# A change to a kernel

A Trainium2 kernel in raw Bass. Each change is traced through the code before it is run; then its result is given, and at the end why.

## The inputs

From the reference program:

~~~python
D_MODEL = 1024
BATCH = 1
SEQ = 512
DEPTH = 2
SSM_EXPAND = 2
SSM_D_INNER = SSM_EXPAND * D_MODEL
SSM_HEAD_DIM = 64
SSM_HEADS = SSM_D_INNER // SSM_HEAD_DIM
SSM_GROUPS = 4
SSM_STATE = 128
SSM_CONV = 4
SSM_CHUNK = 128
SSM_CONV_DIM = SSM_D_INNER + 2 * SSM_GROUPS * SSM_STATE
DIFF_HEADS = 8
DIFF_HEAD_DIM = 64
DIFF_QK_WIDTH = DIFF_HEADS * 2 * DIFF_HEAD_DIM
DIFF_V_WIDTH = DIFF_HEADS * 2 * DIFF_HEAD_DIM
ATTN_BLOCK = 128
ROPE_THETA = 10000.0
D_FF = 4 * D_MODEL
N_ADA = 6
EPS = 1e-5
IN_PROJ_WIDTHS = (SSM_D_INNER, SSM_CONV_DIM, SSM_HEADS, DIFF_QK_WIDTH, DIFF_QK_WIDTH, DIFF_V_WIDTH, D_MODEL, D_MODEL)
IN_PROJ_WIDTH = sum(IN_PROJ_WIDTHS)
kernel_name = "hybrid_ssd_diffattn_gated_block"
_drawn_inputs = setup_inputs
def setup_inputs(seed: int = 0) -> dict:
    key = jax.random.key(seed)
    ks = jax.random.split(key, 32)
    f32 = jnp.float32
    L = DEPTH
    def nrm(k, shape, scale):
        return jax.random.normal(k, shape, f32) * scale
    u_dt = jax.random.uniform(ks[10], (L, SSM_HEADS), f32)
    dt0 = jnp.exp(u_dt * (math.log(0.1) - math.log(0.001)) + math.log(0.001))
    dt_bias = dt0 + jnp.log(-jnp.expm1(-dt0))
    a0 = jax.random.uniform(ks[11], (L, SSM_HEADS), f32, 1.0, 16.0)
    return {
        "x": nrm(ks[0], (BATCH, SEQ, D_MODEL), 1.0),
        "c": nrm(ks[1], (BATCH, D_MODEL), 1.0),
        "w_ada": nrm(ks[2], (L, D_MODEL, N_ADA * D_MODEL), 0.5 * D_MODEL ** -0.5),
        "b_ada": nrm(ks[3], (L, N_ADA * D_MODEL), 0.02),
        "norm1_g": 1.0 + nrm(ks[4], (L, D_MODEL), 0.05),
        "w_in": nrm(ks[5], (L, D_MODEL, IN_PROJ_WIDTH), D_MODEL ** -0.5),
        "conv_w": nrm(ks[6], (L, SSM_CONV, SSM_CONV_DIM), SSM_CONV ** -0.5),
        "conv_b": nrm(ks[7], (L, SSM_CONV_DIM), 0.02),
        "dt_bias": dt_bias,
        "a_log": jnp.log(a0),
        "d_skip": 1.0 + nrm(ks[12], (L, SSM_HEADS), 0.1),
        "ssm_norm_g": 1.0 + nrm(ks[13], (L, SSM_D_INNER), 0.05),
        "lam_q1": nrm(ks[14], (L, DIFF_HEAD_DIM), 0.1),
        "lam_k1": nrm(ks[15], (L, DIFF_HEAD_DIM), 0.1),
        "lam_q2": nrm(ks[16], (L, DIFF_HEAD_DIM), 0.1),
        "lam_k2": nrm(ks[17], (L, DIFF_HEAD_DIM), 0.1),
        "subln_g": 1.0 + nrm(ks[18], (L, 2 * DIFF_HEAD_DIM), 0.05),
        "w_ssm_out": nrm(ks[19], (L, SSM_D_INNER, D_MODEL), SSM_D_INNER ** -0.5),
        "w_attn_out": nrm(ks[20], (L, DIFF_V_WIDTH, D_MODEL), DIFF_V_WIDTH ** -0.5),
        "w_out": nrm(ks[21], (L, D_MODEL, D_MODEL), D_MODEL ** -0.5),
        "norm2_g": 1.0 + nrm(ks[22], (L, D_MODEL), 0.05),
        "w_ff1": nrm(ks[23], (L, D_MODEL, D_FF), D_MODEL ** -0.5),
        "w_ff2": nrm(ks[24], (L, D_FF, D_MODEL), D_FF ** -0.5),
        "final_g": 1.0 + nrm(ks[25], (D_MODEL,), 0.05),
    }
def setup_inputs(seed=0):
    import zlib
    import numpy as np
    out = dict(_drawn_inputs(seed))
    spreads = {}
    factors = {'norm1_g': 2.825,
     'conv_b': 8.0,
     'd_skip': 22.428,
     'ssm_norm_g': 4.93,
     'lam_q1': 3.178,
     'lam_k1': 3.831,
     'lam_q2': 3.069,
     'lam_k2': 4.256,
     'subln_g': 6.879}
    for name, (base, spread) in spreads.items():
        noise = np.random.default_rng([zlib.crc32(name.encode()), seed]).standard_normal(out[name].shape)
        drawn = base * np.exp(spread * noise) if base else spread * noise
        out[name] = __import__('jax').numpy.asarray(drawn.astype(out[name].dtype))
    for name, factor in factors.items():
        out[name] = (out[name] * factor).astype(out[name].dtype)
    return out
~~~

## The kernel

This version passes the check below. Parts that the changes do not touch are left out, as marked.

~~~python
from contextlib import ExitStack
import numpy as np
import concourse.bass as bass
from concourse import mybir
F32 = mybir.dt.float32
F32R = mybir.dt.float32r
ALU = mybir.AluOpType
ACT = mybir.ActivationFunctionType
AX_X = mybir.AxisListType.X
P = 128
DEPTH, D, S = 2, 1024, 512
KB = D // P
TB = S // P
DI = 2 * D
GROUPS, STATE, HD = 4, 128, 64
HEADS = DI // HD
# ... lines 17 to 20 left out
CONV = 4
CONV_BLOCKS = (DI + 2 * GROUPS * STATE) // P
EPS = 1e-5
UW = 256
N_C, N_Z, N_O, N_Q, N_AT, N_AO, N_WO, N_FF = 12, 8, 8, 3, 17, 4, 4, 32
# ... lines 26 to 28 left out
U_AT = U_Q + N_Q
U_AO = U_AT + N_AT
U_WO = U_AO + N_AO
U_FF = U_WO + N_WO
UNITS = U_FF + N_FF
# ... lines 34 to 66 left out
EARLY = [(0, m) for m in range(8, 18, 2)]
LATE = [(0, m) for m in range(18, 24)] + [(1, m) for m in range(ADA)]
N_FIRST, N_EARLY, N_LATE = len(FIRST), len(EARLY), len(LATE)
N_LATE_AO = 2
SEGS = 3
# ... lines 72 to 86 left out
NPAR = C_OML + 1
K_C, K_FG, K_ID = 0, KB, 2 * KB
# ... lines 89 to 95 stand in the diff
    g, r = divmod(tick, HG)
    if not 0 <= tick < T_POST or (r == 6 and g + 1 == GROUPS):
# ... lines 98 to 139 left out
TOTAL, BASE = {}, {}
# ... lines 141 to 143 left out
        TOTAL[_name] = TOTAL.get(_name, 0) + _rounds * _n
PER = {phase: signals for phase, _, signals in PHASES}
class Step:
    def __init__(self, layer, phase, i=0):
        self.layer, self.phase, self.i, self.seen = layer, phase, i, {}
    def __call__(self, name):
        k = self.seen.get(name, 0)
        self.seen[name] = k + 1
        return self.at(name, k)
    def at(self, name, k):
        per = PER[self.phase][name]
        base = BASE[self.phase, name]
        return self.layer * TOTAL[name] + base + self.i * per + k
    def end(self):
        for name, k in self.seen.items():
            assert k == PER[self.phase][name], (self.phase, name, k)
def build(nc, stream, dtw, params, consts, ropes, xT, xsave, out):
    ctx = ExitStack()
    with ctx:
        at = [nc.sbuf_base + (-nc.sbuf_base) % 32]
# ... lines 164 to 175 left out
        w_hi = place("w_hi", [P, 2, KB, UW], F32R, r_hi)
        w_lo = place("w_lo", [P, 2, KB, UW], F32R, r_lo)
        h_hi = place("h_hi", [P, KB, S], F32R, region(K16))
        h_lo = place("h_lo", [P, KB, S], F32R, region(K16))
        r_op = region(2 * K16)
        op_hi = place("op_hi", [P, KB, S], F32R, r_op)
        op_lo = place("op_lo", [P, KB, S], F32R, r_op + K16)
# ... lines 183 to 190 left out
        pre = place("pre", [P, 2, S], F32, r_op)
# ... lines 192 to 207 left out
        dtw_hi = place("dtw_hi", [P, KB, P], F32R, r_g + 10 * T2)
        dtw_lo = place("dtw_lo", [P, KB, P], F32R, r_g + 12 * T2)
# ... lines 210 to 231 left out
        y_out = place("y_out", [P, KB, S], F32, r_g + K16)
# ... lines 233 to 237 left out
        sq = place("sq", [P, 2, S], F32, r_z)
        ss = place("ss", [P, S], F32, r_z + 2 * T2)
        rope_cos = place("rope_cos", [P, S], F32, r_z)
        rope_sin = place("rope_sin", [P, S], F32, r_z + T2)
        def small(name, cols, dt=F32, rows=P):
            return place(name, [rows, cols], dt, region(cols * 4))
        con = small("con", NCON)
        par = small("par", NPAR)
        ident = con[:, K_ID:K_ID + P]
        first = small("first", 2 + 2 * KB)
        ones, cact = first[:, 0:2], first[:, 2:2 + 2 * KB]
        g1h = small("g1h", KB)
        ada = small("ada", 6 * KB)
        ada_v = ada[:, :].rearrange("p (a k) -> p a k", a=6)
        cw = small("cw", (CONV + 1) * CONV_BLOCKS)
        amul = small("amul", 2 * KB)
# ... lines 254 to 266 left out
        gb = [ps(f"gemm{b}") for b in range(4)]
        ab = [ps(f"aux{b}") for b in range(4)]
        def sem(name):
            return ctx.enter_context(nc.semaphore(name))
        raw_in = [[sem(f"raw_in{s}{h}") for h in range(2)] for s in range(2)]
        hi_ready, lo_ready = sem("hi_ready"), sem("lo_ready")
        gemm_done = sem("gemm_done")
        bank_free = [sem("bank_free0"), sem("bank_free1")]
        aux_full = [sem(f"aux_full{b}") for b in range(4)]
        aux_free = [sem(f"aux_free{b}") for b in range(4)]
        first_in = [sem(f"first_in{n}") for n in range(N_FIRST)]
        pe_in = [sem(f"pe_in{n}") for n in range(len(FIRST_PE))]
        early_in = [sem(f"early_in{n}") for n in range(EARLY_BUFS)]
        late_in = [sem("late_in0"), sem("late_in1")]
        ada_step, ada_out = sem("ada_step"), sem("ada_out")
        ada_full, ada_read = sem("ada_full"), sem("ada_read")
        con_in, par_in, dtw_in, x_in = sem("con_in"), sem("par_in"), sem("dtw_in"), sem("x_in")
        x_saved, x_back, rope_in, out_done = sem("x_saved"), sem("x_back"), sem("rope_in"), sem("out_done")
        ready = sem("ready")
        c_tanh = sem("c_tanh")
# ... lines 287 to 295 stand in the diff
            return total_at(l, "mid", name, k)
        def full_at(l, key):
            b, k = BANK_OF[key]
            return mid_at(l, f"bank{b}", k) + 1
        def done_at(l, n, half=1):
            return (l * UNITS + n) * 2 + (half + 1 + DONE_CREDIT)
        def lo_at(l, n, half):
            return (l * UNITS + n) * 2 + (half + 1)
        def raw_at(l, n):
            return (l * UNITS_H + n // 2 + 1) * 32
        def freed_at(l, n):
# ... lines 307 to 313 left out
        def sp_program(sp):
# ... lines 315 to 328 left out
            def unit(l, n):
                for half in range(2):
                    if l * UNITS + n >= 2:
                        sp.wait_ge(lo_ready, lo_at(l, n - 2, half))
                    load(l, n, half)
# ... lines 334 to 357 left out
            for l in range(DEPTH):
# ... lines 359 to 385 left out
                for n in range(U_FF, UNITS):
# ... lines 387 to 391 left out
                    if l == 0 and N_LATE_AO <= m < N_LATE:
                        sp.wait_ge(ada_step, step_at(N_FIRST + N_EARLY + m - 2))
                        piece(ada_late[m % 2], *LATE[m], late_in[m % 2])
# ... lines 395 to 403 stand in the diff
            pe.sem_inc(gemm_done, DONE_CREDIT)
            pe.wait_ge(con_in, 16)
            pe.wait_ge(ready, 1)
            def aux(step, b):
                pe.wait_ge(aux_free[b], step(f"bank{b}") + AUX_CREDIT)
                return ab[b]
# ... lines 410 to 415 left out
            def open_half(l, n, half):
                pe.wait_ge(lo_ready, lo_at(l, n, half))
                if half == 0:
                    pe.wait_ge(bank_free[n % 2], freed_at(l, n) - 2)
            def unit_rows(slot, k, hi, lo):
                for j in range(2):
                    o = gb[2 * slot + j][:]
                    cols = slice(j * P, (j + 1) * P)
                    mm(o, w_hi[:, slot, k, cols], hi[:, k, :], start=k == 0, stop=False)
                    mm(o, w_hi[:, slot, k, cols], lo[:, k, :], start=False, stop=False)
# ... lines 426 to 439 stand in the diff
                toks = slice(t * P, (t + 1) * P)
                for k in range(half * KB // 2, (half + 1) * KB // 2):
                    mm(o, h_hi[:, k, toks], w_hi[:, slot, k, :], start=k == 0 and t % 2 == 0, stop=False, skip_group_check=True)
                    mm(o, h_lo[:, k, toks], w_hi[:, slot, k, :], start=False, stop=False, skip_group_check=True)
                    last = mm(o, h_hi[:, k, toks], w_lo[:, slot, k, :], start=False, stop=k == KB - 1, skip_group_check=True)
                if t == TB - 1:
# ... lines 446 to 459 stand in the diff
                    if ready_k:
                        ready_k(k)
                    unit_rows(slot, k, hi, lo)
                    if k == KB // 2 - 1 and between:
                        between()
            def ada_piece(where, bank, c):
                for j in range(2):
                    for k in range(KB):
                        last = mm(bank[:, c + j:c + j + 1], where[:, k, j * P:(j + 1) * P], cact[:, k:k + 1],
                                  start=k == 0, stop=k == KB - 1)
                return last
            def ada_column(n, acc, bank, c, width=2, ways=2):
                pe.wait_ge(ada_step, step_at(n))
                for j in range(width):
                    last = mm(bank[:, c + j:c + j + 1], acc[:, n % ways, j * P:(j + 1) * P], ones[:, 0:1], start=True, stop=True)
                last.then_inc(ada_out, 1)
            def transposes(bank, source, rows=P, cols=P, n=TB):
# ... lines 477 to 514 stand in the diff
                        last = nc.tensor.transpose(b[:, t * HEADS:(t + 1) * HEADS], dt_x[:, t * P:(t + 1) * P],
                                                   ident[0:HEADS, 0:HEADS])
                    last.then_inc(aux_full[3], 1)
                def sums_of_dt():
                    b = aux(st, 2)
                    pe.wait_ge(S_["dt_v"], st.at("dt_v", 0) + 1)
                    for t in range(TB):
                        last = mm(b[0:HEADS, t * P:(t + 1) * P], tok[:, t, 0:HEADS], con[:, K_TRI:K_TRI + P],
                                  start=True, stop=True)
                    last.then_inc(aux_full[2], 1)
                def dt_to_tokens():
                    b = aux(st, 3)
                    pe.wait_ge(S_["dt_v"], st.at("dt_v", 1) + 1)
                    for t in range(TB):
                        last = nc.tensor.transpose(b[:, t * P:t * P + 2 * HEADS], dt_rows[:, t * P:(t + 1) * P],
                                                   ident[0:2 * HEADS, 0:2 * HEADS])
                    last.then_inc(aux_full[3], 1)
                def mid_part(p):
                    n, k = divmod(p, KB)
                    if k % (KB // 2) == 0:
                        open_half(l, n, k // (KB // 2))
                    if U_Z <= n < U_O or n == U_Q + 2 or (U_AT <= n < U_AO and AT_UNITS[n - U_AT][0] == "v"):
                        unit_tokens(n % 2, k)
                    elif U_O <= n < U_Q:
                        pair = (n - U_O) // 4
                        if n in (U_O, U_O + 4):
                            pe.wait_ge(S_["y_lo"], mid_at(l, "y_lo", 8 * pair + k) + 1)
                        unit_rows(n % 2, k, y_hi[pair], y_lo[pair])
                    else:
                        unit_rows(n % 2, k, h_hi, h_lo)
                def fill(first, count):
                    for p in range(first, first + count):
                        mid_part(p)
# ... lines 548 to 562 stand in the diff
                    if r % 2 == 0:
# ... lines 564 to 567 left out
                    for t in range(TB):
                        last = mm(b[:, t * P + (r % 2) * HD:t * P + (r % 2 + 1) * HD], seg[:, r % SEGS, t, :],
# ... lines 570 to 688 left out
                def late(n):
                    if l == 0 and 0 <= n < N_LATE:
                        layer, m = LATE[n]
                        bank, c = (ab[3], 2 * m) if layer else (ab[2], 2 * n)
                        ada_column(N_FIRST + N_EARLY + n, late_acc, bank, c)
                        if n == ADA_G2 or n == N_LATE - 1:
                            pe.drain().then_inc(ada_full, 1)
                for u in range(N_AO):
                    def turned(k):
                        pe.wait_ge(S_["o_lo"], mid_at(l, "o_lo", k) + 1)
                    if l == 0 and u == 2:
                        pe.wait_ge(aux_free[2], full_at(l, ("o", AH - 1)) + AUX_CREDIT)
                    unit(l, U_AO + u, op_hi, op_lo, turned if u == 0 else None, lambda: late(u - 2))
                pe.drain().then_inc(ada_full, 1)
# ... lines 703 to 734 stand in the diff
                convert(l, n, 1)
            def full(l, key):
                b = BANK_OF[key][0]
                act.wait_ge(aux_full[b], full_at(l, key))
# ... lines 739 to 756 stand in the diff
            def lambdas(step):
                act.wait_ge(S_["lam"], step.at("lam", 0) + 1)
                A(lams[:, 2:4], lams[:, 0:2], ACT.Exp)
                A(a_neg[0:HEADS, 0:1], par[0:HEADS, C_ALOG:C_ALOG + 1], ACT.Exp).then_inc(S_["lam"], 1)
            act.wait_ge(con_in, 16)
# ... lines 762 to 768 stand in the diff
                    dtw_high(l)
# ... lines 770 to 780 stand in the diff
                A(dt_x[:], b[0:HEADS, :], ACT.Identity, bias=par[0:HEADS, C_DTB:C_DTB + 1]).then_inc(aux_free[2], 1)
                act.drain().then_inc(S_["dt_a"], 1)
                def exp_of_dt():
                    act.wait_ge(aux_full[3], st.at("bank3", 0) + 1)
# ... lines 785 to 981 left out
                convert_unit(l, U_AO + 2 + N_AO - 1)
# ... lines 983 to 991 stand in the diff
                    last_round = i == 3
                    for u in range(8):
                        if u < 6 or not last_round:
                            convert_unit(l, U_FF + i * 8 + u + 2)
                        if last_round and u == 6 and l + 1 < DEPTH:
                            dtw_high(l + 1)
                        if last_round and u == 7 and l + 1 < DEPTH:
# ... lines 999 to 1005 stand in the diff
                                c = 2 * (u % 2) + j
                                act.wait_ge(S_["u_lo"], sf.at("u_lo", 2 * u + j - 4) + (1 + U_CREDIT))
# ... lines 1008 to 1013 stand in the diff
            def full(step, b):
                dve.wait_ge(aux_full[b], step(f"bank{b}") + 1)
                return ab[b]
# ... lines 1017 to 1024 left out
            settle = dve.drain
            v.memset(ones[:], 1.0)
            v.memset(half[:], -0.5)
            dve.sem_inc(S_["layer"], LAYER_CREDIT)
# ... lines 1029 to 1032 left out
            dve.sem_inc(S_["xb"], X_CREDIT)
# ... lines 1034 to 1037 left out
            dve.sem_inc(S_["rope"], ROPE_CREDIT)
            dve.sem_inc(S_["gt_used"], GT_CREDIT)
            dve.wait_ge(c_tanh, 1)
            TS(cact[:, 0:KB], con[:, K_C:K_C + KB], 0.5, None, ALU.mult)
# ... lines 1042 to 1061 stand in the diff
                for k in range(KB):
                    if k == 0:
                        if n >= ways:
                            dve.wait_ge(ada_out, n - 1 + OUT_CREDIT)
# ... lines 1066 to 1070 left out
            def take_ada(nth, l, bank, c, first, last):
                dve.wait_ge(ada_full, nth)
                dve.wait_ge(par_in, (l + 1) * 16)
                TT(ada[:, first:last], bank[:, c:c + last - first], par[:, C_BADA + first:C_BADA + last], ALU.add)
                dve.drain().then_inc(ada_read, 1)
            def scales(m):
                scale_at, norm_at = ((1, C_N1), (4, C_N2))[m]
# ... lines 1078 to 1098 stand in the diff
                lv = par[:, C_LAM:C_LAM + 4 * AD].rearrange("p (a b n) -> p a b n", a=2, b=2)
                TT(lamw[:].rearrange("p (a n) -> p a n", a=2), lv[:, :, 0, :], lv[:, :, 1, :], ALU.mult)
# ... lines 1101 to 1103 left out
            def dtw_low(step):
                dve.wait_ge(S_["dtw"], step.at("dtw", 0) + 1)
                TT(dtw_lo[:], dtw_raw[:], dtw_hi[:].bitcast(F32), ALU.subtract).then_inc(S_["dtw"], 1)
            for l in range(DEPTH):
# ... lines 1108 to 1127 stand in the diff
                settle()
                TT(lams[:, 0:1], lams[:, 1:2], par[:, C_LI:C_LI + 1], ALU.subtract)
                def steps_of_dt():
                    dve.wait_ge(S_["dt_a"], st.at("dt_a", 1) + 1)
# ... lines 1132 to 1382 left out
                def late(n):
                    if l == 0 and n < N_LATE:
                        ada_piece(N_FIRST + N_EARLY + n, ada_late[n % 2], (late_in[n % 2], (n // 2 + 1) * 16), late_acc)
                dve.wait_ge(bank_free[(U_AO - 1) % 2], freed_at(l, U_AO - 1))
                for u in range(N_AO):
# ... lines 1388 to 1395 left out
                    for k in range(2 * u, 2 * u + 2):
                        dve.wait_ge(S_["mix_hi"], st("mix_hi") + 1)
                        TT(h_lo[:, k], mix[:, k], h_hi[:, k].bitcast(F32), ALU.subtract).then_inc(S_["mix_lo"], 1)
                    if u < N_LATE_AO:
                        late(u)
                if l == 0:
# ... lines 1402 to 1416 stand in the diff
                    for u in range(4):
                        for j in range(2):
# ... lines 1419 to 1429 left out
                    for u in range(4):
                        if i == 3 and u == 3 and l + 1 < DEPTH:
                            take_ada(5, l + 1, ab[3], 0, 0, 5 * KB)
                            TS(g1h[:], ada_v[:, 2, :], 0.5, None, ALU.mult)
                            scales(0)
# ... lines 1435 to 1443 stand in the diff
                                dve.drain().then_inc(S_["xb"], 1)
                        if i == 3:
# ... lines 1446 to 1464 stand in the diff
                for q in range(2 * half, 2 * half + 2):
                    ks = slice(2 * q, 2 * q + 2)
# ... lines 1467 to 1473 left out
            for l in range(DEPTH):
# ... lines 1475 to 1522 left out
                for part in HALVES_AT[T_END]:
# ... lines 1524 to 1533 stand in the diff
        @block.sync
        def _(sp):
# ... lines 1536 to 1560 left out
    parts = [_units(a["w_ada"][l]), _units(bc), _units(xs), _units(gs), _units(ga)]
# ... lines 1562 to 1589 left out
    con = np.zeros((P, NCON), np.float32)
# ... lines 1591 to 1606 left out
    con, ropes = _consts(a)
# ... lines 1608 to 1623 left out
~~~

## The check

Each version is built for the chip and then run in the instruction-level simulator with its race detector on. The run must end, and the outputs must be finite and agree with the reference within bounds. A version can fail by a data race, a semaphore race, a deadlock, NaN or inf, wrong values, a read of memory that it has not written, or a refusal by the build. The simulator fills memory that was never written with NaN and refuses most reads of bytes that still belong to an earlier tile. The race detector takes semaphore waits and drains, with what follows from them, as order. Queue order serves between TensorE's matmuls and transposes, except in the row-tile case below; on another engine it does not order a compute instruction's write after an earlier compute instruction's read, whatever the distance. It also counts as data races, when nothing orders them, two engines on one PSUM bank and 32-partition quadrant, reads included; two matmuls from different row tiles of one tiling mode into one bank and quadrant; and two Pool instructions in which different Q7 cores both read or both write the same 16 partitions, the cores being counted from each operand's start partition. A wait on an engine's compute instruction covers its earlier compute instructions. Most reads of SBUF or PSUM bytes last written under another tensor's name are refused, padding included.

## Change 1, to the kernel above

~~~diff
--- before.py
+++ after.py
@@ -89,7 +89,9 @@
 K_TRI, K_NEG = K_ID + P, K_ID + 2 * P
 K_SEL = K_NEG + P
 NCON = K_SEL + HEADS
-NORM = {"sq": 8, "sq_used": 8, "ss": 1, "ms": 1, "rs": 1, "xb": 8, "pre": 8, "h_hi": 8, "h_lo": 8, "bank0": 1, "bank1": 1}
+NORM = {"sq": 10, "sq_used": 10, "ss": 2, "ms": 2, "rs": 2, "xb": 10, "pre": 16, "h_hi": 16, "h_lo": 16, "bank0": 3, "bank1": 1}
+SIDES = [slice(0, S // 2), slice(S // 2, S)]
+X_PARTS = [(k, slice(0, S)) for k in range(KB - 2)] + [(k, side) for side in SIDES for k in (KB - 2, KB - 1)]
 PAIRS = AH // 2
 ATT = [(pair, h, j) for pair in range(PAIRS) for h in range(2) for j in range(TB)]
 def step_at_tick(tick):
@@ -287,9 +289,9 @@
         rows_out, seg_in = sem("rows_out"), [sem(f"seg_in{n}") for n in range(SEGS)]
         S_ = {name: sem("s_" + name) for name in TOTAL if not name.startswith("bank")}
         LO_CREDIT, DONE_CREDIT, BANK_CREDIT, AUX_CREDIT, LAYER_CREDIT = 0, 4, 2, 1, 1
-        SILU_CREDIT, U_CREDIT, ROPE_CREDIT, Z_CREDIT, OUT_CREDIT, X_CREDIT = 4, 4, 2, 1, 2, KB
+        SILU_CREDIT, U_CREDIT, ROPE_CREDIT, Z_CREDIT, OUT_CREDIT, X_CREDIT = 4, 4, 2, 1, 2, len(X_PARTS)
         GT_CREDIT = 2
-        COLUMN_UNITS = (U_WO + N_WO - 1, UNITS - 1)
+        SPLIT_UNITS = (U_WO + N_WO - 1, UNITS - 1)
         def total_at(l, phase, name, k):
             return l * TOTAL[name] + (BASE[phase, name] + k)
         def mid_at(l, name, k):
@@ -395,9 +397,10 @@
                 if l + 1 < DEPTH:
                     sp.wait_ge(S_["u_lo"], total_at(l, "ff", "u_lo", 4 * 8 + U_CREDIT))
                     load_dtw(l + 1)
-            for k in range(KB):
-                sp.wait_ge(S_["pre"], DEPTH * TOTAL["pre"] + k + 1)
-                sp.dma_start(out[:, k], y_out[:, k]).then_inc(out_done, 16)
+            for side in range(2):
+                for k in range(0, KB, 2):
+                    sp.wait_ge(S_["pre"], DEPTH * TOTAL["pre"] + side * KB + k + 2)
+                    sp.dma_start(out[:, k:k + 2, SIDES[side]], y_out[:, k:k + 2, SIDES[side]]).then_inc(out_done, 16)
             sp.wait_ge(out_done, KB * 16)
         def pe_program(pe):
             mm = nc.tensor.matmul
@@ -426,14 +429,35 @@
                     last = mm(o, w_lo[:, slot, k, cols], hi[:, k, :], start=False, stop=k == KB - 1)
                 if k in (KB // 2 - 1, KB - 1):
                     last.then_inc(gemm_done, 1)
-            def unit_column(slot, j, hi, lo):
-                o = gb[2 * slot + j][:]
-                cols = slice(j * P, (j + 1) * P)
-                for k in range(KB):
-                    mm(o, w_hi[:, slot, k, cols], hi[:, k, :], start=k == 0, stop=False)
-                    mm(o, w_hi[:, slot, k, cols], lo[:, k, :], start=False, stop=False)
-                    last = mm(o, w_lo[:, slot, k, cols], hi[:, k, :], start=False, stop=k == KB - 1)
-                last.then_inc(gemm_done, 1)
+            def unit_side(slot, k, side, hi, lo):
+                cols = SIDES[side]
+                for j in range(2):
+                    o = gb[2 * slot + j][:, cols]
+                    ws = slice(j * P, (j + 1) * P)
+                    mm(o, w_hi[:, slot, k, ws], hi[:, k, cols], start=k == 0, stop=False)
+                    mm(o, w_hi[:, slot, k, ws], lo[:, k, cols], start=False, stop=False)
+                    last = mm(o, w_lo[:, slot, k, ws], hi[:, k, cols], start=False, stop=k == KB - 1)
+                if side and k in (KB // 2 - 1, KB - 1):
+                    last.then_inc(gemm_done, 1)
+            def unit_split(l, n, hi, lo, step):
+                slot = n % 2
+                open_half(l, n, 0)
+                open_half(l, n, 1)
+                for side in range(2):
+                    cols = SIDES[side]
+                    for j in range(2):
+                        o = gb[2 * slot + side][:, SIDES[j]]
+                        ws = slice(j * P, (j + 1) * P)
+                        for k in range(KB):
+                            if side and k == KB // 2 + 1:
+                                if j == 0:
+                                    norm_sum(step, 0)
+                                else:
+                                    norm_spread(step, 0)
+                            mm(o, w_hi[:, slot, k, ws], hi[:, k, cols], start=k == 0, stop=False)
+                            mm(o, w_hi[:, slot, k, ws], lo[:, k, cols], start=False, stop=False)
+                            last = mm(o, w_lo[:, slot, k, ws], hi[:, k, cols], start=False, stop=k == KB - 1)
+                    last.then_inc(gemm_done, 1)
             def unit_tokens(slot, part):
                 half, t = divmod(part, TB)
                 o = gb[2 * slot + t // 2][:, (t % 2) * UW:(t % 2 + 1) * UW]
@@ -446,14 +470,6 @@
                     last.then_inc(gemm_done, 1)
             def unit(l, n, hi, lo, ready_k=None, between=None):
                 slot = n % 2
-                if n in COLUMN_UNITS:
-                    open_half(l, n, 0)
-                    open_half(l, n, 1)
-                    unit_column(slot, 0, hi, lo)
-                    if between:
-                        between()
-                    unit_column(slot, 1, hi, lo)
-                    return
                 for k in range(KB):
                     if k % (KB // 2) == 0:
                         open_half(l, n, k // (KB // 2))
@@ -477,38 +493,41 @@
                 for t in range(n):
                     last = nc.tensor.transpose(bank[0:cols, t * P:t * P + rows], source(t), ident[0:rows, 0:rows])
                 return last
-            def norm_sum(step):
-                pe.wait_ge(S_["ss"], step("ss") + 1)
-                b = aux(step, 0)
-                for t in range(TB):
-                    last = mm(b[:, t:t + 1], ss[:, t * P:(t + 1) * P], ones[:, 0:1], start=True, stop=True)
+            def norm_sum(step, side, read=True):
+                pe.wait_ge(S_["ss"], step.at("ss", side) + 1)
+                pe.wait_ge(aux_free[0], step.at("bank0", side if read else 0) + AUX_CREDIT)
+                for t in range(2 * side, 2 * side + 2):
+                    last = mm(ab[0][:, t:t + 1], ss[:, t * P:(t + 1) * P], ones[:, 0:1], start=True, stop=True)
                 last.then_inc(aux_full[0], 1)
-            def norm_spread(step):
-                pe.wait_ge(S_["rs"], step("rs") + 1)
-                b = aux(step, 1)
-                for t in range(TB):
-                    last = mm(b[:, t * P:(t + 1) * P], rs[:, t:t + 1].broadcast_to([P, P]), ident, start=True, stop=True)
-                last.then_inc(aux_full[1], 1)
+            def norm_spread(step, side):
+                pe.wait_ge(S_["rs"], step.at("rs", side) + 1)
+                if side:
+                    pe.wait_ge(aux_free[0], step.at("bank0", 2) + AUX_CREDIT)
+                else:
+                    pe.wait_ge(aux_free[1], step.at("bank1", 0) + AUX_CREDIT)
+                b = 1 - side
+                for t in range(2 * side, 2 * side + 2):
+                    last = mm(ab[b][:, t * P:(t + 1) * P], rs[:, t:t + 1].broadcast_to([P, P]), ident, start=True, stop=True)
+                last.then_inc(aux_full[b], 1)
             for l in range(DEPTH):
                 st = Step(l, "start")
-                if l:
-                    norm_sum(st)
-                    norm_spread(st)
                 if l == 0:
                     for n in range(2):
                         pe.wait_ge(pe_in[n], 16)
                         ada_piece(ada_pe[n], ab[3], 2 * FIRST_PE[n][1])
                     ada_column(0, ada_acc, ab[3], 2 * FIRST[0][1], 2, N_FIRST)
-                    norm_sum(st)
+                    norm_sum(st, 0)
+                    norm_sum(st, 1, False)
                     pe.wait_ge(pe_in[2], 16)
                     ada_piece(ada_pe[2], ab[3], 2 * FIRST_PE[2][1])
-                    norm_spread(st)
+                    norm_spread(st, 0)
+                    norm_spread(st, 1)
                     for n in range(1, N_FIRST):
                         ada_column(n, ada_acc, ab[3], 2 * FIRST[n][1], 2, N_FIRST)
                     pe.drain().then_inc(ada_full, 1)
-                else:
-                    pe.wait_ge(ada_read, 6)
                 def x_to_tokens():
+                    if l:
+                        pe.wait_ge(ada_read, 6)
                     b = aux(st, 3)
                     pe.wait_ge(S_["dt_a"], st.at("dt_a", 0) + 1)
                     for t in range(TB):
@@ -548,15 +567,22 @@
                     return first + count
                 b = aux(st, 2)
                 pe.wait_ge(S_["dtw"], st.at("dtw", 1) + 1)
-                for k in range(KB):
-                    pe.wait_ge(S_["h_lo"], st.at("h_lo", k) + 1)
-                    mm(b[:], dtw_hi[:, k, :], h_hi[:, k, :], start=k == 0, stop=False)
-                    mm(b[:], dtw_hi[:, k, :], h_lo[:, k, :], start=False, stop=False)
-                    last = mm(b[:], dtw_lo[:, k, :], h_hi[:, k, :], start=False, stop=k == KB - 1)
-                    if k < KB - 1:
-                        mid_part(k)
-                last.then_inc(aux_full[2], 1)
-                mid_part(KB - 1)
+                for side in range(2):
+                    cols = SIDES[side]
+                    for k in range(KB):
+                        if l and side == 0 and k == KB // 2 + 1:
+                            norm_sum(st, 1)
+                        pe.wait_ge(S_["h_lo"], st.at("h_lo", side * KB + k) + 1)
+                        mm(b[:, cols], dtw_hi[:, k, :], h_hi[:, k, cols], start=k == 0, stop=False)
+                        mm(b[:, cols], dtw_hi[:, k, :], h_lo[:, k, cols], start=False, stop=False)
+                        last = mm(b[:, cols], dtw_lo[:, k, :], h_hi[:, k, cols], start=False, stop=k == KB - 1)
+                        if side and k == KB - 1:
+                            last.then_inc(aux_full[2], 1)
+                        if side == 0 and k % (KB // 2) == 0:
+                            open_half(l, 0, k // (KB // 2))
+                        unit_side(0, k, side, h_hi, h_lo)
+                    if l and side == 0:
+                        norm_spread(st, 1)
                 def diagonal(r):
                     g = r // HG
                     b = ab[1]
@@ -703,32 +729,44 @@
                 for u in range(N_WO):
                     def mixed(k):
                         pe.wait_ge(S_["mix_lo"], st("mix_lo") + 1)
-                    unit(l, U_WO + u, h_hi, h_lo, mixed if u == 0 else None)
-                norm_sum(st)
-                norm_spread(st)
+                    if u < N_WO - 1:
+                        unit(l, U_WO + u, h_hi, h_lo, mixed if u == 0 else None)
+                unit_split(l, U_WO + N_WO - 1, h_hi, h_lo, st)
+                for side in range(2):
+                    for u in range(2):
+                        for k in range(KB):
+                            if side == 0 and k % (KB // 2) == 0:
+                                open_half(l, U_FF + u, k // (KB // 2))
+                            if u == 0:
+                                if side == 0 and k == KB // 2 + 1:
+                                    norm_sum(st, 1)
+                                pe.wait_ge(S_["h_lo"], st.at("h_lo", side * KB + k) + 1)
+                            unit_side(u, k, side, h_hi, h_lo)
+                        if side == 0 and u == 0:
+                            norm_spread(st, 1)
                 for i in range(4):
                     sf = Step(l, "ff", i)
-                    for u in range(4):
-                        def normed(k):
-                            pe.wait_ge(S_["h_lo"], st.at("h_lo", k) + 1)
+                    for u in range(2 if i == 0 else 0, 4):
                         n = i * 8 + u - 2 + N_LATE_AO
-                        unit(l, U_FF + i * 8 + u, h_hi, h_lo, normed if i == 0 and u == 0 else None,
-                             (lambda: late(n)) if n >= N_LATE_AO else None)
+                        unit(l, U_FF + i * 8 + u, h_hi, h_lo, None, (lambda: late(n)) if n >= N_LATE_AO else None)
                     for u in range(4):
                         def squared(k):
                             pe.wait_ge(S_["u_lo"], sf("u_lo") + (1 + U_CREDIT))
                         n = i * 8 + u + 2 + N_LATE_AO
-                        unit(l, U_FF + i * 8 + 4 + u, op_hi, op_lo, squared if u == 0 else None, lambda: late(n))
+                        if U_FF + i * 8 + 4 + u in SPLIT_UNITS:
+                            unit_split(l, U_FF + i * 8 + 4 + u, op_hi, op_lo, Step(l + 1, "start"))
+                        else:
+                            unit(l, U_FF + i * 8 + 4 + u, op_hi, op_lo, squared if u == 0 else None, lambda: late(n))
                     sf.end()
                 st.end()
-            norm_sum(Step(DEPTH, "start"))
-            norm_spread(Step(DEPTH, "start"))
+            norm_sum(Step(DEPTH, "start"), 1)
+            norm_spread(Step(DEPTH, "start"), 1)
         def act_program(act):
             A = nc.scalar.activation
             def convert(l, n, half):
                 slot, ks = n % 2, slice(half * KB // 2, (half + 1) * KB // 2)
                 act.wait_ge(raw_in[slot][half], raw_at(l, n))
-                act.wait_ge(gemm_done, done_at(l, n - 2, 1 if (n - 2) % UNITS in COLUMN_UNITS else half))
+                act.wait_ge(gemm_done, done_at(l, n - 2, 1 if (n - 2) % UNITS in SPLIT_UNITS else half))
                 A(w_hi[:, slot, ks], raw[:, slot, ks], ACT.Copy).then_inc(hi_ready, 1)
             def convert_unit(l, n):
                 convert(l, n, 0)
@@ -739,18 +777,24 @@
                 return ab[b]
             def free(key):
                 return aux_free[BANK_OF[key][0]]
-            def squares_of_x(step, ks, new=True):
-                for k in ks:
-                    step("sq")
+            def squares_of_x(step, parts, new=True):
+                for i in parts:
+                    k, cols = X_PARTS[i]
                     if new:
-                        act.wait_ge(S_["xb"], step.at("xb", k) + 1)
-                    if k >= 2:
-                        act.wait_ge(S_["sq_used"], step.at("sq_used", k - 2) + 1)
-                    A(sq[:, k % 2], x[:, k], ACT.Square).then_inc(S_["sq"], 1)
-            def normed_high(step, shift):
-                for k in range(KB):
-                    act.wait_ge(S_["pre"], step("pre") + 1)
-                    A(h_hi[:, k], pre[:, k % 2], ACT.Identity, bias=shift(k)).then_inc(S_["h_hi"], 1)
+                        act.wait_ge(S_["xb"], step.at("xb", i) + 1)
+                    if i >= 2:
+                        act.wait_ge(S_["sq_used"], step.at("sq_used", min(i, KB - 1) - 2) + 1)
+                    A(sq[:, k % 2, cols], x[:, k, cols], ACT.Square).then_inc(S_["sq"], 1)
+            def normed_high(step, shift, between):
+                for side in range(2):
+                    for k in range(KB):
+                        if (side, k) in between:
+                            between[side, k]()
+                        act.wait_ge(S_["pre"], step.at("pre", side * KB + k) + 1)
+                        A(h_hi[:, k, SIDES[side]], pre[:, k % 2, SIDES[side]], ACT.Identity, bias=shift(k))\
+                            .then_inc(S_["h_hi"], 1)
+            def last_squares(step):
+                squares_of_x(step, range(KB, KB + 2))
             def dtw_high(l):
                 act.wait_ge(dtw_in, (l + 1) * 16)
                 A(dtw_hi[:], dtw_raw[:], ACT.Copy).then_inc(S_["dtw"], 1)
@@ -762,7 +806,7 @@
             A(cact[:, KB:2 * KB], con[:, K_C:K_C + KB], ACT.Tanh, scale=0.5).then_inc(c_tanh, 1)
             act.wait_ge(ready, 1)
             act.wait_ge(x_in, 16)
-            squares_of_x(Step(0, "start"), range(KB), False)
+            squares_of_x(Step(0, "start"), range(len(X_PARTS)), False)
             for l in range(DEPTH):
                 st = Step(l, "start")
                 if l == 0:
@@ -770,11 +814,12 @@
                     lambdas(st)
                     act.wait_ge(ada_full, 1)
                     convert_unit(l, 0)
-                    normed_high(st, lambda k: ada_v[:, 0, k:k + 1])
-                    convert_unit(l, 1)
+                    normed_high(st, lambda k: ada_v[:, 0, k:k + 1],
+                                {(1, 1): lambda: convert(l, 1, 0), (1, 4): lambda: convert(l, 1, 1)})
                 else:
-                    convert_unit(l, 1)
-                    normed_high(st, lambda k: ada_v[:, 0, k:k + 1])
+                    normed_high(st, lambda k: ada_v[:, 0, k:k + 1],
+                                {(0, 3): lambda: last_squares(st), (0, 5): lambda: convert(l, 1, 0),
+                                 (0, 7): lambda: convert(l, 1, 1)})
                 st("lam"), st("lam"), st("dtw"), st("dtw")
                 b = ab[2]
                 act.wait_ge(aux_full[2], st.at("bank2", 0) + 1)
@@ -983,9 +1028,10 @@
                 for u in range(N_WO):
                     if u < N_WO - 1:
                         convert_unit(l, U_WO + 2 + u)
-                    squares_of_x(st, range(2 * u, 2 * u + 2))
-                convert_unit(l, U_WO + 2 + N_WO - 1)
-                normed_high(st, lambda k: ada_v[:, 3, k:k + 1])
+                    squares_of_x(st, range(2 * u, 2 * u + 2) if u < N_WO - 1 else range(KB - 2, KB))
+                normed_high(st, lambda k: ada_v[:, 3, k:k + 1],
+                            {(0, 3): lambda: last_squares(st), (0, 5): lambda: convert(l, U_FF + 1, 0),
+                             (0, 7): lambda: convert(l, U_FF + 1, 1)})
                 st_next = Step(l + 1, "start")
                 for i in range(4):
                     sf = Step(l, "ff", i)
@@ -999,7 +1045,7 @@
                             convert_unit(l + 1, 0)
                             lambdas(st_next)
                         if last_round and u >= 4:
-                            squares_of_x(st_next, range(2 * (u - 4), 2 * (u - 4) + 2))
+                            squares_of_x(st_next, range(2 * (u - 4), 2 * (u - 4) + 2) if u < 7 else range(KB - 2, KB))
                         if u < 4:
                             for j in range(2):
                                 act.wait_ge(gemm_done, done_at(l, U_FF + i * 8 + u))
@@ -1008,6 +1054,7 @@
                                 A(relu[:, c], gb[c][:], ACT.Relu).then_inc(bank_free[u % 2], 1)
                                 act.drain().then_inc(S_["relu"], 1)
                                 A(op_hi[:, 2 * u + j, :], relu[:, c], ACT.Square).then_inc(S_["u_hi"], 1)
+            last_squares(Step(DEPTH, "start"))
         def dve_program(dve):
             v = nc.vector
             TT, TS, STT = v.tensor_tensor, v.tensor_scalar, v.scalar_tensor_tensor
@@ -1042,20 +1089,21 @@
             settle()
             STT(cact[:, 0:KB], cact[:, KB:2 * KB], 1.0, cact[:, 0:KB], ALU.add, ALU.mult)
             dve.drain().then_inc(ready, 1)
-            def norm_add(step, ks):
-                for k in ks:
-                    dve.wait_ge(S_["sq"], step("sq") + 1)
+            def norm_add(step, parts):
+                for i in parts:
+                    k, cols = X_PARTS[i]
+                    dve.wait_ge(S_["sq"], step.at("sq", i) + 1)
                     if k == 0:
                         v.tensor_copy(ss[:], sq[:, 0]).then_inc(S_["sq_used"], 1)
                     else:
-                        TT(ss[:], ss[:], sq[:, k % 2], ALU.add).then_inc(S_["sq_used"], 1)
-                    settle()
-                    step("sq_used")
-            def norm_mean(step, summed=False):
-                if not summed:
-                    dve.drain().then_inc(S_["ss"], 1)
-                b = full(step, 0)
-                TS(ms[:], b[:, 0:TB], 1.0 / D, EPS, ALU.mult, ALU.add).then_inc(aux_free[0], 1)
+                        TT(ss[:, cols], ss[:, cols], sq[:, k % 2, cols], ALU.add).then_inc(S_["sq_used"], 1)
+                    settle()
+            def norm_total():
+                dve.drain().then_inc(S_["ss"], 1)
+            def norm_mean(step, side, sums=None):
+                dve.wait_ge(aux_full[0], step.at("bank0", side if sums is None else sums) + 1)
+                TS(ms[:, 2 * side:2 * side + 2], ab[0][:, 2 * side:2 * side + 2], 1.0 / D, EPS, ALU.mult, ALU.add)\
+                    .then_inc(aux_free[0], 1)
                 dve.drain().then_inc(S_["ms"], 1)
             def ada_piece(n, where, landed, acc, ways=2):
                 dve.wait_ge(*landed)
@@ -1078,21 +1126,50 @@
                 STT(amul[:, m * KB:(m + 1) * KB], ada_v[:, scale_at, :], 1.0,
                     par[:, norm_at:norm_at + KB], ALU.add, ALU.mult)
                 settle()
-            def norm(step, mul, shift):
-                b = full(step, 1)
+            def norm(step, side, mul, shift, between):
+                cols = SIDES[side]
+                if side:
+                    dve.wait_ge(aux_full[0], step.at("bank0", 2) + 1)
+                else:
+                    dve.wait_ge(aux_full[1], step.at("bank1", 0) + 1)
+                b = ab[1 - side]
                 for k in range(KB + 1):
+                    if k in between:
+                        between[k]()
                     if k < KB:
                         if shift is not None and k >= 2:
-                            dve.wait_ge(S_["h_hi"], step.at("h_hi", k - 2) + 1)
-                        dst = pre[:, k % 2] if shift is not None else y_out[:, k]
-                        STT(dst, x[:, k], mul(k), b[:], ALU.mult, ALU.mult).then_inc(S_["pre"], 1)
+                            dve.wait_ge(S_["h_hi"], step.at("h_hi", side * KB + k - 2) + 1)
+                        dst = pre[:, k % 2, cols] if shift is not None else y_out[:, k, cols]
+                        STT(dst, x[:, k, cols], mul(k), b[:, cols], ALU.mult, ALU.mult).then_inc(S_["pre"], 1)
                         if k == KB - 1:
-                            dve.drain().then_inc(aux_free[1], 1)
+                            dve.drain().then_inc(aux_free[1 - side], 1)
                     if k and shift is not None:
-                        dve.wait_ge(S_["h_hi"], step("h_hi") + 1)
-                        STT(h_lo[:, k - 1], pre[:, (k - 1) % 2], shift(k - 1), h_hi[:, k - 1].bitcast(F32), ALU.add,
-                            ALU.subtract).then_inc(S_["h_lo"], 1)
+                        dve.wait_ge(S_["h_hi"], step.at("h_hi", side * KB + k - 1) + 1)
+                        STT(h_lo[:, k - 1, cols], pre[:, (k - 1) % 2, cols], shift(k - 1),
+                            h_hi[:, k - 1, cols].bitcast(F32), ALU.add, ALU.subtract).then_inc(S_["h_lo"], 1)
                         settle()
+            def last_x(l, n, side, gain):
+                dve.wait_ge(gemm_done, done_at(l, n, side))
+                cols = SIDES[side]
+                for j in range(2):
+                    k = KB - 2 + j
+                    last = STT(x[:, k, cols], gb[2 * (n % 2) + side][:, SIDES[j]], gain(k), x[:, k, cols], ALU.mult, ALU.add)
+                    if j:
+                        last.then_inc(bank_free[n % 2], 1)
+                    dve.drain().then_inc(S_["xb"], 1)
+            def closing_norm(l, n, step, gain, mul, shift, x_ends):
+                last_x(l, n, 0, gain)
+                norm_add(step, (KB - 2, KB - 1))
+                norm_total()
+                norm_mean(step, 0)
+                def x_end():
+                    last_x(l, n, 1, gain)
+                    x_ends()
+                def sum_end():
+                    norm_add(step, (KB, KB + 1))
+                    norm_total()
+                norm(step, 0, mul, shift, {3: x_end, 5: sum_end, 7: lambda: norm_mean(step, 1)})
+                norm(step, 1, mul, shift, {})
             def of_params(step):
                 TS(cw[:], par[:, C_CW:C_CW + (CONV + 1) * CONV_BLOCKS], 0.5, None, ALU.mult)
                 TT(subg[:], par[:, C_SUB:C_SUB + 1], par[:, C_OML:C_OML + 1], ALU.mult)
@@ -1108,20 +1185,23 @@
                 st = Step(l, "start")
                 if l == 0:
                     ada_piece(0, ada_first[0], (first_in[0], 16), ada_acc, N_FIRST)
-                    norm_add(st, range(KB))
-                    dve.drain().then_inc(S_["ss"], 1)
+                    norm_add(st, range(len(X_PARTS)))
+                    norm_total()
+                    norm_total()
                     for n in range(1, N_FIRST):
                         ada_piece(n, ada_first[n], (first_in[n], 16), ada_acc, N_FIRST)
                         if n == 2:
-                            norm_mean(st, True)
+                            norm_mean(st, 0, 1)
+                            norm_mean(st, 1)
                     dve.wait_ge(par_in, 16)
                     of_params(st)
                     dtw_low(st)
                     take_ada(1, l, ab[3], 0, 0, 2 * KB)
                     scales(0)
+                    for side in range(2):
+                        norm(st, side, lambda k: amul[:, k:k + 1], lambda k: ada_v[:, 0, k:k + 1], {})
                 else:
-                    norm_mean(st)
-                norm(st, lambda k: amul[:, k:k + 1], lambda k: ada_v[:, 0, k:k + 1])
+                    take_ada(5, l, ab[3], 5 * KB, 5 * KB, 6 * KB)
                 dve.wait_ge(S_["lam"], st.at("lam", 1) + 1)
                 TT(lams[:, 1:2], lams[:, 3:4], lams[:, 2:3], ALU.subtract)
                 TS(a_neg[0:HEADS, 1:2], a_neg[0:HEADS, 0:1], -1.0, None, ALU.mult)
@@ -1402,15 +1482,15 @@
                     take_ada(3, l, ab[2], 0, 2 * LATE[0][1], 2 * LATE[N_LATE_AO][1])
                     scales(1)
                 dve.wait_ge(x_back, (l + 1) * 16)
-                for u in range(N_WO):
+                for u in range(N_WO - 1):
                     for j in range(2):
-                        dve.wait_ge(gemm_done, done_at(l, U_WO + u, j if U_WO + u in COLUMN_UNITS else 1))
+                        dve.wait_ge(gemm_done, done_at(l, U_WO + u))
                         STT(x[:, 2 * u + j], gb[2 * (u % 2) + j][:], g1h[:, 2 * u + j:2 * u + j + 1], x[:, 2 * u + j],
                             ALU.mult, ALU.add).then_inc(bank_free[u % 2], 1)
                         dve.drain().then_inc(S_["xb"], 1)
                     norm_add(st, range(2 * u, 2 * u + 2))
-                norm_mean(st)
-                norm(st, lambda k: amul[:, KB + k:KB + k + 1], lambda k: ada_v[:, 3, k:k + 1])
+                closing_norm(l, U_WO + N_WO - 1, st, lambda k: g1h[:, k:k + 1], lambda k: amul[:, KB + k:KB + k + 1],
+                             lambda k: ada_v[:, 3, k:k + 1], lambda: None)
                 st_next = Step(l + 1, "start")
                 for i in range(4):
                     sf = Step(l, "ff", i)
@@ -1435,9 +1515,11 @@
                             scales(1)
                             dtw_low(st_next)
                             of_params(st_next)
+                        n = U_FF + i * 8 + 4 + u
+                        if n in SPLIT_UNITS:
+                            break
                         for j in range(2):
-                            n = U_FF + i * 8 + 4 + u
-                            dve.wait_ge(gemm_done, done_at(l, n, j if n in COLUMN_UNITS else 1))
+                            dve.wait_ge(gemm_done, done_at(l, n))
                             STT(x[:, 2 * u + j], gb[2 * (u % 2) + j][:], ada_v[:, 5, 2 * u + j:2 * u + j + 1],
                                 x[:, 2 * u + j], ALU.mult, ALU.add).then_inc(bank_free[u % 2], 1)
                             if i == 3:
@@ -1446,19 +1528,20 @@
                             norm_add(st_next, range(2 * u, 2 * u + 2))
                         late(i * 8 + 4 + u + N_LATE_AO)
                     settle()
-                dve.drain().then_inc(S_["layer"], 1)
-                if l + 1 < DEPTH:
-                    take_ada(5, l + 1, ab[3], 5 * KB, 5 * KB, 6 * KB)
-            last_step = Step(DEPTH, "start")
-            norm_mean(last_step)
-            norm(last_step, lambda k: con[:, K_FG + k:K_FG + k + 1], None)
+                more = l + 1 < DEPTH
+                closing_norm(l, UNITS - 1, st_next, lambda k: ada_v[:, 5, k:k + 1],
+                             (lambda k: amul[:, k:k + 1]) if more else (lambda k: con[:, K_FG + k:K_FG + k + 1]),
+                             (lambda k: ada_v[:, 0, k:k + 1]) if more else None,
+                             lambda: dve.drain().then_inc(S_["layer"], 1))
         def pool_program(pool):
             gp = nc.gpsimd
             def power(src, dst):
                 return gp.tensor_tensor(dst[:], src[:], half[:], ALU.pow)
             def rsqrt_of_x(step):
-                pool.wait_ge(S_["ms"], step("ms") + 1)
-                power(ms, rs).then_inc(S_["rs"], 1)
+                for side in range(2):
+                    cols = slice(2 * side, 2 * side + 2)
+                    pool.wait_ge(S_["ms"], step.at("ms", side) + 1)
+                    gp.tensor_tensor(rs[:, cols], ms[:, cols], half[:, cols], ALU.pow).then_inc(S_["rs"], 1)
             def low(l, n, half):
                 slot = n % 2
                 pool.wait_ge(hi_ready, lo_at(l, n, half))
@@ -1524,10 +1607,10 @@
                     low(l, part // 2, part % 2)
                 rsqrt_of_o(AH - 1)
                 st = Step(l, "mix")
-                for n in range(U_AO + 1, U_FF + 2):
+                for n in range(U_AO + 1, U_FF + 1):
                     low_unit(l, n)
                 rsqrt_of_x(st)
-                for n in range(U_FF + 2, UNITS):
+                for n in range(U_FF + 1, UNITS):
                     low_unit(l, n)
             rsqrt_of_x(Step(DEPTH, "start"))
         block = ctx.enter_context(nc.Block())
~~~

### Trace

1. Hunks in order.
- `NORM`: counts grow (sq 10, ss 2, h_lo 16, bank0 3); `SIDES` and `X_PARTS` (six whole blocks, then k=6,7 per side) are new.
- Credits: `X_CREDIT` becomes 10; `COLUMN_UNITS` becomes `SPLIT_UNITS`.
- SP: output stores per side, two k each, waiting on `pre`.
- PE: `unit_side` writes `gb[2*slot+j][:, cols]`; `unit_split` writes `gb[2*slot+side][:, SIDES[j]]` and calls `norm_sum`/`norm_spread`.
- PE `unit`: column branch removed.
- PE `norm_sum`, `norm_spread` per side on `ab[0]`, `ab[1]`; `ada_read` wait moves into `x_to_tokens`.
- PE dt matmuls into `ab[2]` per side, with `unit_side(0, ...)`.
- PE mix/ff: `unit_split` for the last units; first two ff units by side.
- ACT: `squares_of_x` by part, `normed_high` by side, converts moved inside it, `last_squares`.
- DVE: `norm_add`, `norm_mean`, `norm` by side; `last_x`, `closing_norm`; `take_ada(5, ...)` for columns 40..47 moved.
- Pool: `rsqrt_of_x` per side; `low_unit(U_FF+1)` moves after it.

2. Do the written-bits survive? The Trainium skill, "PSUM — Partial Sum Buffer", states that a first matmul clears the bits of the whole bank, not the data. In `unit_side` each bank j holds side 0's group, k=0..7, finished before side 1's `start=k == 0`. In the mix loop the order is side 0 u0, side 0 u1, side 1 u0, side 1 u1, on banks 0,1 and 2,3. In `unit_split`, j=0 ends before j=1 opens in the same bank. `ab[2]` likewise. The interleaved norm matmuls go to `ab[0]`/`ab[1]`. No open group loses its bits.

3. Bank0 counts, with base B and `AUX_CREDIT` 1. Closing norm: `norm_sum(0)` waits free B+1, full becomes B+1; `norm_mean(0)` waits B+1, free becomes B+2. `norm_sum(1)` waits B+2, full B+2; `norm_mean(1)` makes free B+3. `norm_spread(1)` waits B+3, full B+3; `norm(side 1)` waits B+3 and frees. Layer 0: `norm_sum(st, 1, False)` waits only B+1, and `norm_mean(st, 0, 1)` waits full B+2, so both sums end before any read. Three increments each, matching `"bank0": 3`.

4. `gemm_done`: `unit_side` increments only for `side and k in (3, 7)`, twice per unit. At k=3 of side 1 weight rows 0..3 have served both sides, so `convert(n+2, 0)` may overwrite them. `unit_split` increments once per side, and `convert` waits for half 1 there. `bank_free`: `last_x` increments once per side, two per unit as before. `out_done`: 2 × 4 DMAs × 16 = 128 = `KB * 16`.

5. Is there a cycle in the mix closing? PE `unit_split` side 1, j=0, k=5 needs `ss`, which needs only `last_x` side 0 and squares 6, 7. At j=1 it needs `rs`, from Pool after `low_unit(U_FF)`, whose convert waits on unit U_WO+2. DVE `x_end` at k=3 needs side 1 done, which follows the spread. ACT `last_squares` at (0,3) needs `xb` 8, 9 from `x_end`; DVE reaches k=3 with `h_hi` index 1, already issued. PE `norm_sum(st, 1)` at k=5 needs `sum_end`, reached with `h_hi` 3. Pool waits `ms` 1 from DVE k=7, which needs `h_hi` 5; ACT (0,5) first runs `convert(U_FF+1, 0)`, waiting on the split unit's end, already met, and on `raw_in`. That load waits on `lo_ready` of U_FF−1, issued before `rsqrt_of_x`. PE `open_half(U_FF+1)` comes after `norm_spread(st, 1)`, and Pool reaches that low. The chain closes. For layer 1's start the Pool order around unit 0 and 1 is left out.

6. `sq` reuse. Waits are on `sq_used` index `min(i, 7) - 2`. Part 6 (slot 0, side 0) waits on part 4, the last whole reader of slot 0. Part 7 waits on part 5. Part 8 (slot 0, side 1) waits on part 5, which covers part 4; part 9 waits on part 5. Parts 6, 7 touch the other columns. Ordered.

7. `ss`, `ms`, `rs`, `pre`. `norm_sum(0)` reads `ss` columns 0..255 while `sum_end` writes 256..511. `ms` and `rs` columns 0:2 and 2:4 are disjoint. `norm_mean(1)` reads `ab[0]` after full B+2, and PE's next write waits for its free. In `norm` side 1, `pre[:, k % 2, cols]` for k<2 is fresh columns; k≥2 waits `h_hi` 8+k−2, and `settle()` follows each `h_lo` read. Pool's two `pow` instructions are parted by the `ms` wait and use the same partitions per core.

8. `pre` lies on `r_op` with `op_hi`, [P, KB, S] in 4 bytes: `pre[:, 0]` is `op_hi[:, 0]`, `pre[:, 1]` is `op_hi[:, 1]`. In layer 0's ff closing, `unit_split(..., op_hi, op_lo, ...)` still reads `op_hi` while DVE's `norm` side 0 starts. Does it overlap? `pre[:, k % 2, 0:256]` is written after `aux_full[1]` from `norm_spread(step, 0)`. PE's side-0 reads precede that. The remaining PE reads are `hi[:, k, 256:512]`, k=5..7. Disjoint. Side 1 of `pre` waits on `norm_spread(st, 1)`, later than the whole unit.

9. The mix closing has the same question for `h_hi`/`h_lo`: `unit_split` reads them as operands while `normed_high` and `norm` rewrite side 0. ACT's write waits `pre` 0, which follows `aux_full[1]`, after PE's side-0 reads; PE then reads side 1 only. Side 1 writes follow `aux_full[0]` B+3. In mix, `pre` overwrites `op_hi`, last read by the AO units, long covered.

10. `x` and `gb`. `last_x` side 0 reads `gb[2*slot]` while PE writes `gb[2*slot+1]`: another bank. `last_x` side 1 writes `x[:, 6:8, 256:512]` while ACT's squares 6, 7 read side 0. ACT's read precedes later DVE writes through `sq` waits. In `last_x`, j=0 is followed by a drain. After the split unit (slot 1), U_FF+1 opens banks 2, 3 on `bank_free[1]`, met by `x_end`. At layer 1's start unit 1 comes later still.

11. Moved `take_ada(5, l, ab[3], 40, 40, 48)`. It writes `ada[:, 40:48]` after `closing_norm`, whose `gain` read `ada_v[:, 5]`, with drains between. It reads `ab[3]`; PE's `x_to_tokens` writes `ab[3]` only after `ada_read` 6, which this call raises. Removed with the old position: the early wait on PE, which guarded only `ab[3]` in the printed lines. `par_in` is `(l+1)*16` = 32 as before. ACT's `shift` read of `ada_v[:, 0]` comes via `pre`, after the earlier take.

12. The `layer` increment now fires at k=3 of side 0, after the last `x` write and its drain, as before relative to `x`; its waiters are left out. Final stores: side 0, k=0 waits base+2; side 1, k=6 waits base+16, the last STT. `y_out` side columns match. DVE increments `pre` in order.

13. `st("...")` counting: the removed `step("ss")` and `step("rs")` calls leave names unseen, so `end()` asserts nothing on them. `aux(st, 2)` is unchanged. Matmul outputs are 256 fp32 columns at most within one bank; each DVE instruction has one PSUM input.

14. No fault follows from the printed lines. The riskiest new access is `pre[:, k % 2, cols]` and `h_hi` side 0 being written while `unit_split` still runs; `dve.wait_ge(aux_full[1], step.at("bank1", 0) + 1)` and the disjoint columns close it. Remaining risk lies in the omitted Pool order at layer 1's start and the users of `ab[0]`, `sq`'s region and `layer`. The version is expected to pass.

Verdict before the run: it passes the check (chance of passing: 66 in 100).

### Result

The version passed the check. It also gave the right result on a Trainium2 chip.

## Why change 1 passed

A near version failed with a data race:

~~~text
PsumBankConflict: PSUM bank conflict (core 0): DVE READ(aux0) and the earlier PE WRITE(aux0) both use PSUM bank 4, partitions 0-31, and nothing orders them: the earlier instruction is PE instruction #38 and engine DVE is only synchronized with PE instructions through #36.
Prior Instruction I-1067 :  PE Matmult out=[dt.float32@aux0_set+3:[[512, 128], [1, 1]]] in=[dt.float32@first_125_set:[[18, 128], [1, 1]], dt.float32@ss_120_set+384:[[512, 128], [1, 128]]] start_tensor_calc=True stop_tensor_calc=True tile_size=(128, 128) tile_position=(0, 0)  update:S[aux_full0]++1
[cut]
~~~

From that version to this one (the hunks that bear on the fault; 15 others are left out):

~~~diff
--- before.py
+++ after.py
@@ -463,5 +458,5 @@
                             mm(o, w_hi[:, slot, k, ws], lo[:, k, cols], start=False, stop=False)
                             last = mm(o, w_lo[:, slot, k, ws], hi[:, k, cols], start=False, stop=k == KB - 1)
-                        last.then_inc(gemm_done if j else split_done, 1)
+                    last.then_inc(gemm_done, 1)
             def unit_tokens(slot, part):
                 half, t = divmod(part, TB)
@@ -499,7 +494,7 @@
                     last = nc.tensor.transpose(bank[0:cols, t * P:t * P + rows], source(t), ident[0:rows, 0:rows])
                 return last
-            def norm_sum(step, side):
+            def norm_sum(step, side, read=True):
                 pe.wait_ge(S_["ss"], step.at("ss", side) + 1)
-                pe.wait_ge(aux_free[0], step.at("bank0", 0) + AUX_CREDIT)
+                pe.wait_ge(aux_free[0], step.at("bank0", side if read else 0) + AUX_CREDIT)
                 for t in range(2 * side, 2 * side + 2):
                     last = mm(ab[0][:, t:t + 1], ss[:, t * P:(t + 1) * P], ones[:, 0:1], start=True, stop=True)
@@ -1052,5 +1046,5 @@
                             lambdas(st_next)
                         if last_round and u >= 4:
-                            squares_of_x(st_next, range(2 * (u - 4), 2 * (u - 4) + 2) if u < 7 else range(KB - 2, KB + 1))
+                            squares_of_x(st_next, range(2 * (u - 4), 2 * (u - 4) + 2) if u < 7 else range(KB - 2, KB))
                         if u < 4:
                             for j in range(2):
@@ -1107,6 +1101,6 @@
             def norm_total():
                 dve.drain().then_inc(S_["ss"], 1)
-            def norm_mean(step, side):
-                dve.wait_ge(aux_full[0], step.at("bank0", side) + 1)
+            def norm_mean(step, side, sums=None):
+                dve.wait_ge(aux_full[0], step.at("bank0", side if sums is None else sums) + 1)
                 TS(ms[:, 2 * side:2 * side + 2], ab[0][:, 2 * side:2 * side + 2], 1.0 / D, EPS, ALU.mult, ALU.add)\
                     .then_inc(aux_free[0], 1)
~~~

The tightest place is PSUM bank `ab[0]`. The change writes it twice with sums, two columns per side, and VectorE reads the sums twice; side 1's spread then fills the bank a third time, for `norm` to read. The rule comes from the message and from the Trainium skill, "PSUM — Partial Sum Buffer": two engines on one bank and quadrant collide even at different addresses.

In the near version both layer-0 sums ran back to back, and `norm_mean` for side 0 waited only for `step.at("bank0", side) + 1`, the first sum. The message names the TensorE access: `aux0_set+3` from `ss_120_set+384` with `aux_full0` incremented, which is t=3, the last matmul of side 1's sum. VectorE was synchronized only through #36, two instructions earlier, at the end of side 0's sum. The message as printed does not name the reader; it is likely the `TS` of `norm_mean(st, 0)`, on columns 0:2.

Here `norm_mean(st, 0, 1)` waits for the second increment, so both sums end before any read. In the closing norms the other order is used: `step.at("bank0", side if read else 0) + AUX_CREDIT` holds side 1's sum until side 0's mean has freed the bank. The near version lacked that wait as well; the message shown does not say whether it raced there. This version also gave the right result on the chip.

The trace in hindsight. Step 3 decided it: it recounted `aux_full[0]` and `aux_free[0]` and saw that `norm_mean(st, 0, 1)` waits for both sums. Step 14 ranked `pre` and `h_hi` as riskiest; the near version broke on `ab[0]` instead.

Step 8 is false in "The remaining PE reads are `hi[:, k, 256:512]`, k=5..7": `lo[:, k, cols]` of `op_lo` and the weights are read too, none on `pre`'s bytes, so the finding stands. Step 10 is false in saying that side 1 of `x` is written while squares 6 and 7 read side 0: `norm_add(step, (KB - 2, KB - 1))` has already waited for both, so the order is tighter than stated. Step 13's limit of 256 columns holds only for the matmuls that the change adds; `unit_rows` still writes a whole bank.

Steps 5 and 12 rested on left-out lines (Pool order at layer 1's start, the waiters of `layer`), and step 14 named unseen users of `ab[0]` and of `sq`'s region. The pass settles these for the check.

To carry over. When one PSUM bank is split by columns into halves filled and read at different times, check that each read waits for every matmul that can still be writing that bank, or that the next matmul waits for the read. Check separately any call site where both halves are issued back to back.
